# A change to a kernel

A Trainium2 kernel in Tile. Each change is traced through the code before it is run; then its result is given, and at the end why.

## The inputs

From the reference program:

~~~python
D_MODEL = 2048
BATCH = 1
SEQ = 256
DEPTH = 4
CHUNK = 64
N_MIXERS = 3
HEAD_DIM = 128
MIX_WIDTH = (3 * D_MODEL) // 4
MIX_HEADS = MIX_WIDTH // HEAD_DIM
MEM_WIDTH = D_MODEL // 4
MEM_HEADS = MEM_WIDTH // HEAD_DIM
BRANCH_WIDTH = MIX_WIDTH + MEM_WIDTH
N_MEM = 256
GMLP_GROUP = 128
Q_BLOCK = 128
DIFF_HEAD_DIM = HEAD_DIM // 2
REL_BUCKETS = 32
REL_MAX_DIST = 128
EPS = 1e-6
NEG = -1e30
A_IN = 2 * MIX_WIDTH + MEM_WIDTH + BRANCH_WIDTH
B_IN = 3 * MIX_WIDTH + MIX_HEADS + MEM_WIDTH + BRANCH_WIDTH
C_IN = 3 * MIX_WIDTH + MEM_WIDTH + BRANCH_WIDTH
N_A = (DEPTH + 2) // 3
N_B = (DEPTH + 1) // 3
N_C = DEPTH // 3
kernel_name = 'hybrid_gmlp_fox_diffattn_memory_trunk'
_drawn_inputs = setup_inputs
def setup_inputs(seed: int = 0) -> dict:
    key = jax.random.key(seed)
    it = iter(jax.random.split(key, 32))
    nrm = lambda shape, s: s * jax.random.normal(next(it), shape, jnp.float32)
    gain = lambda shape: 1.0 + 0.05 * jax.random.normal(next(it), shape, jnp.float32)
    din = D_MODEL ** -0.5
    return {
        'x': nrm((BATCH, SEQ, D_MODEL), 1.0),
        'mem': nrm((BATCH, N_MEM, D_MODEL), 1.0),
        'mem_norm_g': gain((D_MODEL,)),
        'rel_bias': nrm((REL_BUCKETS, MIX_HEADS), 0.5),
        'norm_g': gain((DEPTH, D_MODEL)),
        'w_mem_kv': nrm((DEPTH, D_MODEL, 2 * MEM_WIDTH), din),
        'mem_q_norm_g': gain((DEPTH, HEAD_DIM)),
        'mem_k_norm_g': gain((DEPTH, HEAD_DIM)),
        'w_out': nrm((DEPTH, BRANCH_WIDTH, D_MODEL), 0.5 * BRANCH_WIDTH ** -0.5),
        'a_w_in': nrm((N_A, D_MODEL, A_IN), din),
        'a_ln_g': gain((N_A, MIX_WIDTH)),
        'a_ln_b': nrm((N_A, MIX_WIDTH), 0.02),
        'a_w_s': nrm((N_A, MIX_HEADS, GMLP_GROUP, GMLP_GROUP), GMLP_GROUP ** -0.5),
        'a_b_s': 1.0 + nrm((N_A, MIX_HEADS, GMLP_GROUP), 0.1),
        'b_w_in': nrm((N_B, D_MODEL, B_IN), din),
        'b_b_f': jax.random.uniform(next(it), (N_B, MIX_HEADS), jnp.float32, 1.0, 4.0),
        'b_q_norm_g': gain((N_B, HEAD_DIM)),
        'b_k_norm_g': gain((N_B, HEAD_DIM)),
        'c_w_in': nrm((N_C, D_MODEL, C_IN), din),
        'c_q_norm_g': gain((N_C, DIFF_HEAD_DIM)),
        'c_k_norm_g': gain((N_C, DIFF_HEAD_DIM)),
        'c_lam': nrm((N_C, 4, DIFF_HEAD_DIM), 0.1),
        'c_subln_g': gain((N_C, 2 * DIFF_HEAD_DIM)),
    }
def setup_inputs(seed=0):
    import zlib
    import numpy as np
    out = dict(_drawn_inputs(seed))
    spreads = {}
    factors = {'mem_norm_g': 8.0,
     'mem_q_norm_g': 8.0,
     'mem_k_norm_g': 8.0,
     'a_ln_g': 5.528,
     'a_ln_b': 8.0,
     'b_b_f': 2.684,
     'b_q_norm_g': 8.0,
     'b_k_norm_g': 8.0,
     'c_q_norm_g': 7.012,
     'c_k_norm_g': 7.361,
     'c_subln_g': 8.0}
    for name, (base, spread) in spreads.items():
        noise = np.random.default_rng([zlib.crc32(name.encode()), seed]).standard_normal(out[name].shape)
        drawn = base * np.exp(spread * noise) if base else spread * noise
        out[name] = __import__('jax').numpy.asarray(drawn.astype(out[name].dtype))
    for name, factor in factors.items():
        out[name] = (out[name] * factor).astype(out[name].dtype)
    return out
~~~

## The kernel

This version passes the check below.

~~~python
import math
from contextlib import ExitStack
import concourse.bass as bass
import concourse.tile as tile
from concourse import mybir
from concourse._compat import with_exitstack
from concourse.masks import make_identity
F32 = mybir.dt.float32
F32R = mybir.dt.float32r
BF16 = mybir.dt.bfloat16
AF = mybir.ActivationFunctionType
ALU = mybir.AluOpType
AX = mybir.AxisListType
ET = mybir.EngineType
PSUM = bass.MemoryType.PSUM
DRAM = bass.MemoryType.DRAM
P = 128
D = 2048
S = 256
DEPTH = 4
KT = D // P
CW = 512
HD = 128
NH = 12
EPS = 1e-6
NEG = -1e30
BIG = 3.0e38
BIAS_PITCH = 512
RAW_BUFS = 4
PART_BUFS = 4
LAM_LAYER = 2
LAM_INIT = 0.8 - 0.6 * math.exp(-0.3 * LAM_LAYER)
G_MQ, G_MK, G_BQ, G_BK, G_CQ, G_CK, G_SUB = 0, 4, 8, 9, 10, 11, 12
@with_exitstack
def trunk_kernel(
    ctx: ExitStack,
    tc: tile.TileContext,
    x: bass.AP,
    x_t: bass.AP,
    mem: bass.AP,
    mem_t: bass.AP,
    gk_in: bass.AP,
    gains_in: bass.AP,
    bf_in: bass.AP,
    lam_in: bass.AP,
    bs_in: bass.AP,
    ln_in: bass.AP,
    ws_in: bass.AP,
    rel_in: bass.AP,
    onehot_in: bass.AP,
    w_kv: bass.AP,
    w_a: bass.AP,
    w_b: bass.AP,
    w_c: bass.AP,
    w_f: bass.AP,
    w_o: bass.AP,
    out: bass.AP,
):
    nc = tc.nc
    const = ctx.enter_context(tc.tile_pool(name="const", bufs=1))
    wpool = ctx.enter_context(tc.tile_pool(name="wpool", bufs=3))
    act = ctx.enter_context(tc.tile_pool(name="act", bufs=1))
    heads = ctx.enter_context(tc.tile_pool(name="heads", bufs=2))
    tmp = ctx.enter_context(tc.tile_pool(name="tmp", bufs=2))
    small = ctx.enter_context(tc.tile_pool(name="small", bufs=32))
    dram = ctx.enter_context(tc.tile_pool(name="dram", bufs=1, space=DRAM))
    ps_acc = ctx.enter_context(tc.tile_pool(name="ps_acc", bufs=4, space=PSUM))
    ps_s = ctx.enter_context(tc.tile_pool(name="ps_s", bufs=2, space=PSUM))
    ps_t = ctx.enter_context(tc.tile_pool(name="ps_t", bufs=2, space=PSUM))
    ctx.enter_context(tc.manual_schedule(engines={ET.PE, ET.Activation, ET.DVE}))
    def piece_sequence():
        seq = []
        for i in range(DEPTH):
            for n in (1, 0):
                seq.append((w_kv[i, n], range(8)))
        for i in range(DEPTH):
            src = (w_a[i // 3], w_b, w_c)[i % 3]
            for n in range(11 if i % 3 == 0 else 14):
                seq.append((src[n], range(8)))
            for n in range(4):
                seq.append((w_o[i, n], range(8) if n else (0, 1, 2, 3, 6, 7, 4, 5)))
        return [(src, kp) for src, order in seq for kp in order]
    pieces = piece_sequence()
    raws, parts = {}, {}
    state = {"slot": 0, "raw": 0, "part": 0}
    def load_until(n):
        while state["raw"] < min(n, len(pieces)):
            src, kp = pieces[state["raw"]]
            raw = wpool.tile([P, 1024], F32, tag="raw", name="raw", bufs=RAW_BUFS)
            nc.sync.dma_start(
                raw.rearrange("p (a b) -> p a b", a=2), src[:, 2 * kp : 2 * kp + 2, :]
            )
            raws[state["raw"]] = raw
            state["raw"] += 1
    def split_until(n):
        while state["part"] < min(n, len(pieces)):
            load_until(state["part"] + 1)
            raw = raws.pop(state["part"])
            hi = wpool.tile([P, 1024], F32R, tag="whi", name="whi", bufs=PART_BUFS)
            lo = wpool.tile([P, 1024], F32R, tag="wlo", name="wlo", bufs=PART_BUFS)
            nc.scalar.copy(hi, raw)
            nc.vector.tensor_sub(lo, raw, hi.bitcast(F32))
            parts[state["part"]] = (hi, lo)
            state["part"] += 1
    tasks, fresh, late = [], [], []
    def spawn(gen):
        if next(gen, tasks) is not tasks:
            fresh.append(gen)
    def tick():
        for gen in list(tasks):
            if next(gen, tasks) is tasks:
                tasks.remove(gen)
        tasks.extend(fresh)
        fresh.clear()
    def run_late():
        todo = list(late)
        late.clear()
        for fn in todo:
            fn()
    def between_slots():
        tick()
        split_until(state["slot"] + PART_BUFS)
        load_until(state["slot"] + PART_BUFS + RAW_BUFS)
        run_late()
    def chunk_product(parts_of):
        acc = [
            ps_acc.tile([P, CW], F32, tag="acc", name=f"acc{t}") for t in range(2)
        ]
        for n in range(8):
            between_slots()
            slot = state["slot"]
            kp = pieces[slot][1]
            guard = 0
            while parts_of(kp) is None:
                assert (tasks or fresh) and guard < 100
                tick()
                run_late()
                guard += 1
            xh, xl = parts_of(kp)
            hi, lo = parts.pop(slot)
            for kk in range(2):
                first = n == 0 and kk == 0
                last = n == 7 and kk == 1
                wh = hi[:, kk * CW : (kk + 1) * CW]
                wl = lo[:, kk * CW : (kk + 1) * CW]
                for t in range(2):
                    c = slice(kk * S + t * P, kk * S + (t + 1) * P)
                    nc.tensor.matmul(acc[t], xh[:, c], wh, start=first, stop=False)
                    nc.tensor.matmul(acc[t], xh[:, c], wl, start=False, stop=False)
                    nc.tensor.matmul(acc[t], xl[:, c], wh, start=False, stop=last)
            state["slot"] += 1
        return acc
    gk = const.tile([P, 5 * KT], F32, name="gk")
    nc.gpsimd.dma_start(gk, gk_in)
    def new_parts(kind, kp):
        hi = act.tile([P, 2 * S], F32R, tag=f"{kind}h{kp}", name=f"{kind}h{kp}")
        lo = act.tile([P, 2 * S], F32R, tag=f"{kind}l{kp}", name=f"{kind}l{kp}")
        return hi, lo
    def scaled_split(hi, lo, src, gcol):
        for kk in range(2):
            c = slice(kk * S, (kk + 1) * S)
            g = gk[:, gcol + kk : gcol + kk + 1]
            nc.scalar.activation(hi[:, c], src[:, c], AF.Copy, scale=g)
            nc.vector.scalar_tensor_tensor(
                lo[:, c], src[:, c], g, hi[:, c].bitcast(F32), ALU.mult, ALU.subtract
            )
    def transposed_piece(src, kind, gbase, kp, dst):
        raw = tmp.tile([P, 2 * S], F32, tag="sq", name="xraw", bufs=2)
        nc.sync.dma_start(
            raw.rearrange("p (a b) -> p a b", a=2), src[:, 2 * kp : 2 * kp + 2, :]
        )
        hi, lo = new_parts(kind, kp)
        scaled_split(hi, lo, raw, gbase + 2 * kp)
        dst[kp] = (hi, lo)
    def load_transposed(src, kind, gbase, dst):
        for kp in range(KT // 2):
            transposed_piece(src, kind, gbase, kp, dst)
            yield
    bparts, xparts = [None] * 8, [None] * 8
    transposed_piece(mem_t, "b", 4 * KT, 0, bparts)
    load_until(1)
    transposed_piece(mem_t, "b", 4 * KT, 1, bparts)
    split_until(1)
    ident = const.tile([P, P], F32, name="ident")
    make_identity(nc, ident)
    expo = const.tile([P, 16], F32, name="expo")
    nc.vector.memset(expo, -0.5)
    gains = const.tile([P, 13], F32, name="gains")
    nc.gpsimd.dma_start(gains, gains_in)
    def rsqrt_mean(dst, sums, n, width):
        nc.vector.tensor_scalar(dst, sums, 1.0 / width, EPS, ALU.mult, ALU.add)
        nc.gpsimd.tensor_tensor(dst, dst, expo[:, :n], ALU.pow)
    def finish_rms(ss, r):
        nc.vector.tensor_reduce(r, ss, AX.X, ALU.add)
        rsqrt_mean(r, r, 2, D)
    def token_rms(src, r):
        ss = small.tile([P, 2, 4], F32, tag="ss", name="ss", bufs=2)
        for n in range(5):
            if n > 0:
                for t in range(2):
                    nc.scalar.activation(
                        xo[t], xo[t], AF.Square, accum_out=ss[:, t, n - 1 : n]
                    )
            if n < 4:
                xo = []
                for t in range(2):
                    row = tmp.tile([P, CW], F32, tag="tb", name="xo", bufs=4)
                    nc.gpsimd.dma_start(
                        row, src[t * P : (t + 1) * P, n * CW : (n + 1) * CW]
                    )
                    xo.append(row)
                yield
        late.append(lambda: finish_rms(ss, r))
    def square_rows(src, rcols):
        sqs = []
        for t in range(2):
            sq = tmp.tile([P, CW], F32, tag="sq", name="sq", bufs=2)
            if rcols is None:
                nc.scalar.activation(sq, src[t], AF.Square)
            else:
                nc.scalar.activation(sq, src[t], AF.Square, scale=rcols[:, t : t + 1])
            sqs.append(sq)
        return sqs
    def norm_factors(sqs, rcols, width):
        n = CW // width
        sc = small.tile([P, 2, 8], F32, tag="sc2", name="sc", bufs=4)
        for t in range(2):
            nc.vector.tensor_reduce(
                sc[:, t, :n], sqs[t].rearrange("p (a b) -> p a b", a=n), AX.X, ALU.add
            )
        nc.vector.tensor_scalar(sc[:, :, :n], sc[:, :, :n], 1.0 / width, EPS, ALU.mult, ALU.add)
        nc.gpsimd.tensor_tensor(
            sc[:, :, :n], sc[:, :, :n], expo.rearrange("p (a b) -> p a b", a=2)[:, :, :n],
            ALU.pow,
        )
        if rcols is not None:
            for t in range(2):
                nc.gpsimd.tensor_tensor(
                    sc[:, t, :n], sc[:, t, :n], rcols[:, t : t + 1].to_broadcast([P, n]),
                    ALU.mult,
                )
        return [sc[:, t, :n] for t in range(2)]
    def times_cols(dst, src, cols, n):
        w = CW // n
        nc.vector.tensor_tensor(
            dst.rearrange("p (a b) -> p a b", a=n),
            src.rearrange("p (a b) -> p a b", a=n),
            cols.unsqueeze(2).to_broadcast([P, n, w]),
            ALU.mult,
        )
    def norm_task(acc, rcols, gain, width, dst, done=None):
        sqs = square_rows(acc, rcols)
        sc = []
        late.append(lambda: sc.extend(norm_factors(sqs, rcols, width)))
        yield
        yield
        qn = []
        for t in range(2):
            q = tmp.tile([P, CW], F32, tag="tb", name="qn", bufs=4)
            times_cols(q, acc[t], sc[t], CW // width)
            qn.append(q)
        for t in range(2):
            yield
            tb = ps_t.tile([P, 4, P], F32, tag="t", name="tb")
            for i in range(4):
                nc.tensor.transpose(tb[:, i, :], qn[t][:, i * P : (i + 1) * P], ident)
            nc.scalar.activation(dst[:, :, t * P : (t + 1) * P], tb, AF.Copy, scale=gain)
        if done:
            done()
    def scaled_rows(acc, rcols, dst):
        for t in range(2):
            nc.scalar.activation(dst[:, t, :], acc[t], AF.Copy, scale=rcols[:, t : t + 1])
    mk_d = [dram.tile([P, 4 * S], F32, name=f"mk_d{i}") for i in range(DEPTH)]
    mv_d = [dram.tile([P, 2 * CW], F32, name=f"mv_d{i}") for i in range(DEPTH)]
    r_mem = act.tile([P, 2], F32, tag="r", name="r_mem", bufs=3)
    r_x = act.tile([P, 2], F32, tag="r", name="r_x", bufs=3)
    def rest_of_mem():
        for kp in range(2, 8):
            transposed_piece(mem_t, "b", 4 * KT, kp, bparts)
            yield
    spawn(rest_of_mem())
    for i in range(DEPTH):
        acc = chunk_product(lambda kp: bparts[kp])
        vv = heads.tile([P, 2, CW], F32, tag="vv", name="mvv")
        def store_values(i=i, acc=acc, vv=vv):
            scaled_rows(acc, r_mem, vv)
            nc.gpsimd.dma_start(mv_d[i], vv.rearrange("p a b -> p (a b)"))
        if i == 0:
            def first_values():
                yield from token_rms(mem, r_mem)
                yield
                store_values()
            spawn(first_values())
        else:
            store_values()
        if i == 2:
            spawn(load_transposed(x_t, "x", 0, xparts))
        if i == 3:
            spawn(token_rms(x, r_x))
        acc = chunk_product(lambda kp: bparts[kp])
        kt = heads.tile([P, 4, S], F32, tag="kT", name="mkt")
        def store_keys(i=i, kt=kt):
            nc.gpsimd.dma_start(mk_d[i], kt.rearrange("p a b -> p (a b)"))
        spawn(norm_task(acc, r_mem, gains[:, G_MK + i : G_MK + i + 1], HD, kt, store_keys))
    ident_b = const.tile([P, P], BF16, name="ident_b")
    nc.vector.tensor_copy(ident_b, ident)
    causal = const.tile([P, P], BF16, name="causal")
    nc.gpsimd.memset(causal, 0.0)
    nc.gpsimd.affine_select(
        causal, causal, pattern=[[-1, P]], compare_op=ALU.is_ge, fill=NEG, base=0,
        channel_multiplier=1,
    )
    bf = const.tile([NH, 1], F32, name="bf")
    nc.gpsimd.dma_start(bf, bf_in)
    bs = const.tile([P, 2 * NH], F32, name="bs")
    nc.gpsimd.dma_start(bs, bs_in)
    qgains = const.tile([P, 13], F32, name="qgains")
    nc.vector.tensor_scalar_mul(qgains, gains, HD ** -0.5)
    nc.vector.tensor_scalar_mul(
        qgains[:, G_CQ : G_CQ + 1], gains[:, G_CQ : G_CQ + 1], (HD // 2) ** -0.5
    )
    subg = const.tile([P, 1], F32, name="subg")
    nc.vector.tensor_scalar_mul(subg, gains[:, G_SUB : G_SUB + 1], 1.0 - LAM_INIT)
    lam_row = const.tile([P, 4 * (HD // 2)], F32, name="lam_row")
    lam_d = lam_in[:, :]
    nc.gpsimd.dma_start(
        lam_row, bass.AP(tensor=lam_d.tensor, offset=lam_d.offset, ap=[[0, P], [1, 2 * HD]])
    )
    neg_lam = const.tile([P, 1], F32, name="neg_lam")
    rel = const.tile([32, NH], F32, name="rel")
    nc.gpsimd.dma_start(rel, rel_in)
    onehot = const.tile([32, 384], F32, name="onehot")
    nc.gpsimd.dma_start(onehot, onehot_in)
    bias_d = dram.tile([NH, P * (BIAS_PITCH + 1)], F32, name="bias_d")
    def diff_setup():
        ls = small.tile([P, 8], F32, tag="sc", name="lsum")
        pr = tmp.tile([P, CW], F32, tag="sq", name="pr", bufs=2)
        for m in range(2):
            nc.vector.tensor_mul(
                pr[:, :64], lam_row[:, m * 128 : m * 128 + 64],
                lam_row[:, m * 128 + 64 : m * 128 + 128],
            )
            nc.vector.tensor_reduce(ls[:, m : m + 1], pr[:, :64], AX.X, ALU.add)
        nc.scalar.activation(ls[:, 2:4], ls[:, :2], AF.Exp)
        nc.vector.tensor_sub(neg_lam, ls[:, 3:4], ls[:, 2:3])
        nc.vector.tensor_scalar(neg_lam, neg_lam, -LAM_INIT, None, ALU.add)
        pb = ps_s.tile([P, CW], F32, tag="s", name="pb")
        nc.tensor.matmul(pb[:NH, :384], rel, onehot, start=True, stop=True)
        wrow = tmp.tile([P, CW], F32, tag="sq", name="wrow", bufs=2)
        nc.vector.tensor_copy(wrow[:NH, :384], pb[:NH, :384])
        bd = bias_d[:, :]
        rows = bass.AP(
            tensor=bd.tensor, offset=bd.offset,
            ap=[[P * (BIAS_PITCH + 1), NH], [BIAS_PITCH + 1, P], [1, 384]],
        )
        nc.gpsimd.dma_start(rows, wrow[:NH, :384].unsqueeze(1).to_broadcast([NH, P, 384]))
    def bias_load(dst):
        bd = bias_d[:, :]
        src = bass.AP(
            tensor=bd.tensor, offset=bd.offset + P - 1,
            ap=[[BIAS_PITCH, P], [P * (BIAS_PITCH + 1), NH], [1, S]],
        )
        nc.gpsimd.dma_start(dst, src)
        nc.vector.memset(dst[:64, :, S - 64 :], NEG)
    def mem_scores(qt, mk, h, t):
        s = ps_s.tile([P, CW], F32, tag="s", name="s")
        nc.tensor.matmul(
            s[:, :S], qt[:, h, t * P : (t + 1) * P], mk[:, h * S : (h + 1) * S],
            start=True, stop=True,
        )
        st = small.tile([P, 8], F32, tag="sc", name="st")
        nc.vector.tensor_reduce(st[:, 0:1], s[:, :S], AX.X, ALU.max, negate=True)
        p = tmp.tile([P, S], F32, tag="p", name="p", bufs=4)
        late.append(
            lambda: nc.scalar.activation(
                p, s[:, :S], AF.Exp, bias=st[:, 0:1], accum_out=st[:, 1:2]
            )
        )
        return p, st, lambda: nc.vector.reciprocal(st[:, 2:3], st[:, 1:2])
    def fox_scores(qt, kt, h, hh, t, bias, cq):
        w = (t + 1) * P
        s = ps_s.tile([P, CW], F32, tag="s", name="s")
        nc.tensor.matmul(
            s[:, :w], qt[:, h, t * P : (t + 1) * P], kt[:, h, :w], start=True, stop=False
        )
        nc.tensor.matmul(s[:, t * P : w], ident_b, causal, start=False, stop=True)
        lg = tmp.tile([P, S], F32, tag="lg", name="lg")
        nc.vector.scalar_tensor_tensor(
            lg[:, :w], s[:, :w], cq[:, t, hh : hh + 1], bias[:, hh, :w],
            ALU.add, ALU.subtract,
        )
        st = small.tile([P, 8], F32, tag="sc", name="st")
        nc.vector.tensor_reduce(st[:, 0:1], lg[:, :w], AX.X, ALU.max, negate=True)
        p = tmp.tile([P, S], F32, tag="p", name="p", bufs=4)
        late.append(
            lambda: nc.scalar.activation(
                p[:, :w], lg[:, :w], AF.Exp, bias=st[:, 0:1], accum_out=st[:, 1:2]
            )
        )
        return p, st, lambda: nc.vector.reciprocal(st[:, 2:3], st[:, 1:2])
    def diff_scores(qt, kt, h, hh, t, bias):
        w = (t + 1) * P
        st = small.tile([P, 8], F32, tag="sc", name="st")
        ss = [ps_s.tile([P, CW], F32, tag="s", name=f"s{m}") for m in range(2)]
        for m in range(2):
            r = slice(64 * m, 64 * m + 64)
            nc.tensor.matmul(
                ss[m][:, :w], qt[r, h, t * P : (t + 1) * P], kt[r, h, :w],
                start=True, stop=True,
            )
        lgs = []
        for m in range(2):
            lg = tmp.tile([P, S], F32, tag="lg", name="lg")
            nc.vector.tensor_tensor_reduce(
                out=lg[:, :w], in0=ss[m][:, :w], in1=bias[:, hh, S - w :], scale=-1.0,
                scalar=BIG, op0=ALU.add, op1=ALU.min, accum_out=st[:, m : m + 1],
            )
            lgs.append(lg)
        ps = [tmp.tile([P, S], F32, tag="p", name="p", bufs=4) for m in range(2)]
        def exps():
            for m in range(2):
                nc.scalar.activation(
                    ps[m][:, :w], lgs[m][:, :w], AF.Exp, bias=st[:, m : m + 1], scale=-1.0,
                    accum_out=st[:, 2 + m : 3 + m],
                )
        def combine():
            nc.vector.reciprocal(st[:, 4:6], st[:, 2:4])
            nc.vector.tensor_mul(st[:, 5:6], st[:, 5:6], neg_lam)
            nc.vector.tensor_scalar(ps[1][:, :w], ps[1][:, :w], st[:, 5:6], None, ALU.mult)
            nc.vector.scalar_tensor_tensor(
                ps[0][:, :w], ps[0][:, :w], st[:, 4:5], ps[1][:, :w], ALU.mult, ALU.add
            )
        late.append(exps)
        return ps[0], st, combine
    def attention_task(scores, vv, finish, ready, diff=False, tiles=lambda t: t + 1):
        while not ready():
            yield
        units = [(t, h) for t in range(2) for h in range(4)]
        mo = [tmp.tile([P, CW], F32, tag="mo", name="mo", bufs=6) for t in range(2)]
        made, turned = {}, {}
        for n in range(len(units) + 3):
            if 0 <= n - 1 < len(units):
                made[n - 1][2]()
            tb = None
            if 0 <= n - 3 < len(units) or 0 <= n - 2 < len(units):
                tb = ps_t.tile([P, CW], F32, tag="t", name="tb")
            if 0 <= n - 3 < len(units):
                t, h = units[n - 3]
                pt, done_st = turned.pop(n - 3)
                f = slice(h * HD, (h + 1) * HD)
                av = tb[:, 2 * P : 2 * P + HD]
                for j in range(tiles(t)):
                    nc.tensor.matmul(
                        av, pt[:, j * P : (j + 1) * P], vv[:, j, f],
                        start=(j == 0), stop=(j == tiles(t) - 1),
                    )
            if 0 <= n - 2 < len(units):
                t, h = units[n - 2]
                p, st, _ = made.pop(n - 2)
                nk = tiles(t)
                for j in range(nk):
                    nc.tensor.transpose(
                        tb[:, j * P : (j + 1) * P], p[:, j * P : (j + 1) * P], ident
                    )
                pt = tmp.tile([P, S], F32, tag="pt", name="pt")
                nc.scalar.copy(pt[:, : nk * P], tb[:, : nk * P])
                turned[n - 2] = (pt, st)
            if n < len(units):
                made[n] = scores(*units[n])
            if 0 <= n - 3 < len(units):
                t, h = units[n - 3]
                f = slice(h * HD, (h + 1) * HD)
                if diff:
                    nc.vector.tensor_copy(mo[t][:, f], av)
                else:
                    nc.vector.tensor_scalar(mo[t][:, f], av, done_st[:, 2:3], None, ALU.mult)
            yield
            if diff and n < len(units):
                yield
        if diff:
            sqs = square_rows(mo, None)
            sc = []
            late.append(lambda: sc.extend(norm_factors(sqs, None, HD)))
            yield
            yield
            for t in range(2):
                times_cols(mo[t], mo[t], sc[t], 4)
        finish(mo)
    def gate_task(acc, rcols, mos, c, dst, pscale):
        sgs = []
        for t in range(2):
            sg = tmp.tile([P, CW], F32, tag="ta", name="sg", bufs=2)
            nc.scalar.activation(sg, acc[t], AF.Silu, scale=rcols[:, t : t + 1])
            sgs.append(sg)
        yield
        while mos[c] is None:
            yield
        br = []
        for t in range(2):
            b = tmp.tile([P, CW], F32, tag="tb", name="br", bufs=4)
            nc.vector.tensor_mul(b, mos[c][t], sgs[t])
            br.append(b)
        for j in range(2):
            yield
            kp = 2 * c + j
            tb = ps_t.tile([P, 4, P], F32, tag="t", name="tb")
            for kk in range(2):
                for t in range(2):
                    f = (2 * j + kk) * P
                    nc.tensor.transpose(tb[:, 2 * kk + t, :], br[t][:, f : f + P], ident)
            tbf = tb.rearrange("p a b -> p (a b)")
            hi, lo = new_parts("b", kp)
            if pscale is None:
                nc.scalar.copy(hi, tbf)
            else:
                nc.scalar.activation(hi, tbf, AF.Copy, scale=pscale)
            def rest(hi=hi, lo=lo, tbf=tbf):
                if pscale is None:
                    nc.vector.tensor_sub(lo, tbf, hi.bitcast(F32))
                else:
                    nc.vector.scalar_tensor_tensor(
                        lo, tbf, pscale, hi.bitcast(F32), ALU.mult, ALU.subtract
                    )
            late.append(rest)
            dst[kp] = (hi, lo)
    def gmlp_norm_task(vs, j, flag):
        lnp = []
        for c in range(3):
            for m in range(2):
                row = tmp.tile([P, CW], F32, tag="mo", name="lnp", bufs=6)
                src = ln_in[j, m : m + 1, c * CW : (c + 1) * CW]
                nc.gpsimd.dma_start(
                    row, bass.AP(tensor=src.tensor, offset=src.offset, ap=[[0, P], [1, CW]])
                )
                lnp.append(row)
        for t in range(2):
            stats = small.tile([P, 3, 6], F32, tag="bn", name="stats", bufs=2)
            for c in range(3):
                nc.vector.bn_stats(stats[:, c, :], vs[c][:, t, :])
            mv = small.tile([P, 8], F32, tag="sc", name="mv")
            nc.vector.bn_aggr(mv[:, 0:2], stats)
            nc.vector.tensor_scalar(mv[:, 1:2], mv[:, 1:2], EPS, None, ALU.add)
            nc.gpsimd.tensor_tensor(mv[:, 1:2], mv[:, 1:2], expo[:, :1], ALU.pow)
            for c in range(3):
                yield
                v = vs[c][:, t, :]
                nc.vector.tensor_scalar(
                    v, v, mv[:, 0:1], mv[:, 1:2], ALU.subtract, ALU.mult
                )
                nc.vector.tensor_mul(v, v, lnp[2 * c])
                nc.vector.tensor_add(v, v, lnp[2 * c + 1])
        flag.append(True)
    def gmlp_mix_task(acc, rcols, v, ws, c, j, mos, flag):
        us = []
        for t in range(2):
            u = tmp.tile([P, CW], F32, tag="ta", name="u", bufs=2)
            nc.scalar.activation(
                u, acc[t], AF.Gelu_apprx_tanh, scale=rcols[:, t : t + 1]
            )
            us.append(u)
        while not flag:
            yield
        yield
        res = []
        for t in range(2):
            sv = ps_s.tile([P, CW], F32, tag="s", name="sv")
            mo = tmp.tile([P, CW], F32, tag="mo", name="mo", bufs=6)
            for h in range(4):
                f = slice(h * HD, (h + 1) * HD)
                nc.tensor.matmul(
                    sv[:, f], ws[:, 4 * c + h, :], v[:, t, f], start=True, stop=True
                )
            def rest(mo=mo, sv=sv, u=us[t]):
                for h in range(4):
                    f = slice(h * HD, (h + 1) * HD)
                    b = NH * j + 4 * c + h
                    nc.vector.scalar_tensor_tensor(
                        mo[:, f], sv[:, f], bs[:, b : b + 1], u[:, f], ALU.add, ALU.mult
                    )
            late.append(rest)
            res.append(mo)
            yield
        mos[c] = res
    cum_d = dram.tile([NH, S], F32, name="cum_d")
    def forget_task(bias, cq, r, mos, flag):
        raw = tmp.tile([P, CW], F32, tag="ta", name="fraw", bufs=2)
        nf = KT * NH
        nc.gpsimd.dma_start(raw[:, :nf], w_f)
        fh = act.tile([P, nf], F32R, tag="fh", name="fh")
        fl = act.tile([P, nf], F32R, tag="fl", name="fl")
        nc.scalar.copy(fh, raw[:, :nf])
        nc.vector.tensor_sub(fl, raw[:, :nf], fh.bitcast(F32))
        yield
        yield
        while mos[3] is None:
            yield
        z = ps_s.tile([P, CW], F32, tag="s", name="z")
        for k in range(KT):
            a = xparts[k // 2][0][:, (k % 2) * S : (k % 2 + 1) * S]
            b = xparts[k // 2][1][:, (k % 2) * S : (k % 2 + 1) * S]
            wh = fh[:, k * NH : (k + 1) * NH]
            wl = fl[:, k * NH : (k + 1) * NH]
            nc.tensor.matmul(z[:NH, :S], wh, a, start=(k == 0), stop=False)
            nc.tensor.matmul(z[:NH, :S], wh, b, start=False, stop=False)
            nc.tensor.matmul(z[:NH, :S], wl, a, start=False, stop=(k == KT - 1))
            if k % 4 == 3:
                yield
        rt = ps_s.tile([P, CW], F32, tag="s", name="rt")
        for t in range(2):
            nc.tensor.matmul(
                rt[:NH, t * P : (t + 1) * P], r[:, t : t + 1].to_broadcast([P, NH]), ident,
                start=True, stop=True,
            )
        f = tmp.tile([P, CW], F32, tag="ta", name="f", bufs=2)
        e = tmp.tile([P, CW], F32, tag="ta", name="e", bufs=2)
        fz, fm = f[:NH, :S], f[:NH, S:]
        ea, ec = e[:NH, :S], e[:NH, S:]
        nc.vector.tensor_copy(ea, rt[:NH, :S])
        nc.vector.tensor_mul(fz, z[:NH, :S], ea)
        nc.vector.tensor_scalar(fz, fz, bf, None, ALU.add)
        yield
        nc.scalar.activation(ea, fz, AF.Abs)
        nc.scalar.activation(ea, ea, AF.Exp, scale=-1.0)
        nc.scalar.activation(ea, ea, AF.Ln, bias=1.0)
        yield
        nc.vector.tensor_scalar(fm, fz, 0.0, None, ALU.min)
        nc.vector.tensor_sub(fm, fm, ea)
        nc.vector.memset(fz, 1.0)
        nc.vector.tensor_tensor_scan(ec, fz, fm, 0.0, ALU.mult, ALU.add)
        nc.gpsimd.dma_start(cum_d, ec)
        cd = cum_d[:, :]
        nc.gpsimd.dma_start(
            bias, bass.AP(tensor=cd.tensor, offset=cd.offset, ap=[[0, P], [S, NH], [1, S]])
        )
        for _ in range(4):
            yield
        tb = ps_t.tile([P, 4, P], F32, tag="t", name="tb")
        for t in range(2):
            nc.tensor.transpose(
                tb[:, t, :NH], ec[:, t * P : (t + 1) * P], ident[:NH, :NH]
            )
        nc.vector.tensor_copy(cq, tb[:, :2, :NH])
        flag.append(True)
    x_d = [
        [[dram.tile([P, CW], F32, name=f"x_d{i}_{n}_{t}") for t in range(2)] for n in range(4)]
        for i in range(DEPTH - 1)
    ]
    def old_rows(i, n):
        res = []
        for t in range(2):
            rows, cols = slice(t * P, (t + 1) * P), slice(n * CW, (n + 1) * CW)
            xo = tmp.tile([P, CW], F32, tag="xo", name="xo", bufs=2)
            nc.gpsimd.dma_start(xo, x[rows, cols] if i == 0 else x_d[i - 1][n][t])
            res.append(xo)
        return res
    def residual_task(acc, i, n, xo, ss, r_next):
        last = i == DEPTH - 1
        xn = []
        for t in range(2):
            rows, cols = slice(t * P, (t + 1) * P), slice(n * CW, (n + 1) * CW)
            xt = tmp.tile([P, CW], F32, tag="tb", name="xn", bufs=4)
            nc.vector.tensor_add(xt, acc[t], xo[t])
            if last:
                nc.sync.dma_start(out[rows, cols], xt)
                continue
            nc.gpsimd.dma_start(x_d[i][n][t], xt)
            xn.append(xt)
        if last:
            return
        def squares():
            for t in range(2):
                sq = tmp.tile([P, CW], F32, tag="sq", name="sq", bufs=2)
                nc.scalar.activation(sq, xn[t], AF.Square, accum_out=ss[:, t, n : n + 1])
        late.append(squares)
        for jj in range(2):
            yield
            kp = 2 * n + jj
            tb = ps_t.tile([P, 4, P], F32, tag="t", name="tb")
            for kk in range(2):
                for t in range(2):
                    f = (2 * jj + kk) * P
                    nc.tensor.transpose(tb[:, 2 * kk + t, :], xn[t][:, f : f + P], ident)
            hi, lo = new_parts("x", kp)
            scaled_split(hi, lo, tb.rearrange("p a b -> p (a b)"), KT * (i + 1) + 2 * kp)
            xparts[kp] = (hi, lo)
        if n == 3:
            finish_rms(ss, r_next)
    for i in range(DEPTH):
        kind, j = i % 3, i // 3
        mk = act.tile([P, 4 * S], F32, tag="mk", name="mk")
        mv = act.tile([P, 2, CW], F32, tag="mv", name="mv")
        nc.gpsimd.dma_start(mk, mk_d[i])
        nc.gpsimd.dma_start(mv.rearrange("p a b -> p (a b)"), mv_d[i])
        mos = [None] * 4
        mixer_scale = subg if kind == 2 else None
        bnext = [None] * 8
        def product():
            return chunk_product(lambda kp: xparts[kp])
        def gate(c):
            acc = product()
            spawn(gate_task(acc, r_x, mos, c, bnext, mixer_scale if c < 3 else None))
        def memory():
            acc = product()
            qt = heads.tile([P, 4, S], F32, tag="qT", name="mqt")
            flag = []
            spawn(
                norm_task(
                    acc, r_x, qgains[:, G_MQ + i : G_MQ + i + 1], HD, qt,
                    lambda: flag.append(True),
                )
            )
            def finish(mo):
                mos[3] = mo
            spawn(
                attention_task(
                    lambda t, h: mem_scores(qt, mk, h, t), mv, finish, lambda: flag,
                    tiles=lambda t: 2,
                )
            )
        if kind == 0:
            ws = act.tile([P, NH, P], F32, tag="bias", name="ws")
            nc.gpsimd.dma_start(ws, ws_in[j])
            nc.vector.memset(ws[64:, :, :64], 0.0)
            vs, flag = [], []
            for c in range(3):
                acc = product()
                v = heads.tile([P, 2, CW], F32, tag=("kT", "kT", "vv")[c], name=f"v{c}")
                for t in range(2):
                    nc.scalar.activation(
                        v[:, t, :], acc[t], AF.Gelu_apprx_tanh, scale=r_x[:, t : t + 1]
                    )
                vs.append(v)
            spawn(gmlp_norm_task(vs, j, flag))
            memory()
            for c in range(3):
                acc = product()
                spawn(gmlp_mix_task(acc, r_x, vs[c], ws, c, j, mos, flag))
                if c == 2 and i == 0:
                    diff_setup()
                gate(c)
                if c == 1:
                    gate(3)
        else:
            memory()
            bias = act.tile([P, NH, S], F32, tag="bias", name="bias")
            fflag = []
            if kind == 1:
                cq = act.tile([P, 2, NH], F32, tag="cq", name="cq")
            else:
                bias_load(bias)
                fflag.append(True)
            width = HD if kind == 1 else HD // 2
            gq, gkc = (G_BQ, G_BK) if kind == 1 else (G_CQ, G_CK)
            for c in range(3):
                ready = []
                acc = product()
                qt = heads.tile([P, 4, S], F32, tag="qT", name="qt")
                spawn(norm_task(acc, r_x, qgains[:, gq : gq + 1], width, qt))
                acc = product()
                kt = heads.tile([P, 4, S], F32, tag="kT", name="kt")
                spawn(
                    norm_task(
                        acc, r_x, gains[:, gkc : gkc + 1], width, kt,
                        lambda ready=ready: ready.append(True),
                    )
                )
                if kind == 1 and c == 0:
                    spawn(forget_task(bias, cq, r_x, mos, fflag))
                acc = product()
                vv = heads.tile([P, 2, CW], F32, tag="vv", name="vv")
                scaled_rows(acc, r_x, vv)
                def finish(mo, c=c):
                    mos[c] = mo
                if kind == 1:
                    sc = lambda t, h, qt=qt, kt=kt, c=c: fox_scores(
                        qt, kt, h, 4 * c + h, t, bias, cq
                    )
                else:
                    sc = lambda t, h, qt=qt, kt=kt, c=c: diff_scores(
                        qt, kt, h, 4 * c + h, t, bias
                    )
                spawn(
                    attention_task(
                        sc, vv, finish, lambda ready=ready: ready and fflag,
                        diff=kind == 2,
                    )
                )
                if c == 1:
                    gate(3)
            for c in range(3):
                gate(c)
        r_next = act.tile([P, 2], F32, tag="r", name="r_x", bufs=3)
        ss = small.tile([P, 2, 4], F32, tag="ss", name="ss", bufs=2)
        for n in range(4):
            xo = old_rows(i, n)
            acc = chunk_product(lambda kp: bnext[kp])
            spawn(residual_task(acc, i, n, xo, ss, r_next))
        r_x = r_next
def _tiles(w, starts):
    import numpy as np
    res = np.empty((len(starts), P, KT, CW), w.dtype)
    for n, s in enumerate(starts):
        res[n] = w[:, s : s + CW].reshape(KT, P, CW).transpose(1, 0, 2)
    return res
def _by_partition(a):
    import numpy as np
    return np.ascontiguousarray(a.reshape(KT, P, -1).transpose(1, 0, 2))
def _onehot():
    import numpy as np
    limits = [1, 2, 3, 4, 5, 6, 7, 8, 12, 16, 23, 32, 46, 64, 91]
    res = np.zeros((32, 384), np.float32)
    for m in range(383):
        rel = m - 255
        b = sum(abs(rel) >= v for v in limits)
        res[b + (16 if rel > 0 else 0), m] = 1.0
    return res
def kernel(**inputs):
    import numpy as np
    import concourse.bacc as _bacc
    from concourse.bass_utils import run_bass_kernel_spmd as _run
    g = {k: np.asarray(v) for k, v in inputs.items()}
    x, mem = g["x"][0], g["mem"][0]
    mixw = NH * HD
    col = lambda a: a.reshape(-1, 1)
    twice = lambda a: np.concatenate([a, a])
    gains = [g["mem_q_norm_g"][i] for i in range(DEPTH)]
    gains += [g["mem_k_norm_g"][i] for i in range(DEPTH)]
    gains += [g["b_q_norm_g"][0], g["b_k_norm_g"][0]]
    gains += [twice(g["c_q_norm_g"][0]), twice(g["c_k_norm_g"][0]), g["c_subln_g"][0]]
    gk = [g["norm_g"][i] for i in range(DEPTH)] + [g["mem_norm_g"]]
    u, v, mq, gt = 0, mixw, 2 * mixw, 2 * mixw + CW
    order_a = [v, v + 512, v + 1024, mq, u, gt, u + 512, gt + 512, gt + 1536, u + 1024, gt + 1024]
    def order_qkv(mq):
        gt = mq + CW
        q, k, v = 0, mixw, 2 * mixw
        res = [mq, q, k, v, q + 512, k + 512, v + 512, gt + 1536, q + 1024, k + 1024, v + 1024]
        return res + [gt, gt + 512, gt + 1024]
    wf = g["b_w_in"][0][:, 3 * mixw : 3 * mixw + NH]
    feeds = [
        ("x", x),
        ("x_t", _by_partition(x.T)),
        ("mem", mem),
        ("mem_t", _by_partition(mem.T)),
        ("gk", np.concatenate([a.reshape(KT, P).T for a in gk], axis=1)),
        ("gains", np.stack(gains, axis=1)),
        ("b_f", col(g["b_b_f"][0])),
        ("lam", g["c_lam"][0]),
        ("b_s", g["a_b_s"].transpose(2, 0, 1).reshape(P, 2 * NH)),
        ("ln", np.stack([g["a_ln_g"], g["a_ln_b"]], axis=1)),
        ("w_s", g["a_w_s"].transpose(0, 3, 1, 2)),
        ("rel_bias", g["rel_bias"]),
        ("onehot", _onehot()),
        ("w_kv", np.stack([_tiles(g["w_mem_kv"][i], [0, CW]) for i in range(DEPTH)])),
        ("w_a", np.stack([_tiles(g["a_w_in"][j], order_a) for j in range(2)])),
        ("w_b", _tiles(g["b_w_in"][0], order_qkv(3 * mixw + NH))),
        ("w_c", _tiles(g["c_w_in"][0], order_qkv(3 * mixw))),
        ("w_f", _by_partition(wf).reshape(P, KT * NH)),
        ("w_o", np.stack([_tiles(g["w_out"][i], [n * CW for n in range(4)]) for i in range(DEPTH)])),
    ]
    nc = _bacc.Bacc("TRN2", target_bir_lowering=False, num_devices=1)
    arrays, args = {}, []
    for name, a in feeds:
        a = np.ascontiguousarray(a)
        arrays[f"in_{name}_dram"] = a
        args.append(
            nc.dram_tensor(
                f"in_{name}_dram", a.shape, mybir.dt.from_np(a.dtype), kind="ExternalInput"
            ).ap()
        )
    args.append(nc.dram_tensor("out_dram", (S, D), F32, kind="ExternalOutput").ap())
    with tile.TileContext(nc) as tc:
        trunk_kernel(tc, *args)
    r = _run(nc, [arrays], core_ids=[0])
    return r.results[0]["out_dram"].reshape(1, S, D)
~~~

## The check

Each version is built for the chip and then run in the instruction-level simulator with its race detector on. The run must end, and the outputs must be finite and agree with the reference within bounds. A version can fail by a data race, a semaphore race, a deadlock, NaN or inf, wrong values, a read of memory that it has not written, or a refusal by the build. The simulator fills memory that was never written with NaN and refuses most reads of bytes that still belong to an earlier tile. Tile gives a tile its slot at its first write; tiles of one tag take their slots in the order in which the code first writes them, while other ready work may be reordered; a deadlock over slots is found when the kernel is built.

## Change 1, to the kernel above

~~~diff
--- before.py
+++ after.py
@@ -67,7 +67,7 @@
     ps_acc = ctx.enter_context(tc.tile_pool(name="ps_acc", bufs=4, space=PSUM))
     ps_s = ctx.enter_context(tc.tile_pool(name="ps_s", bufs=2, space=PSUM))
     ps_t = ctx.enter_context(tc.tile_pool(name="ps_t", bufs=2, space=PSUM))
-    ctx.enter_context(tc.manual_schedule(engines={ET.PE, ET.Activation, ET.DVE}))
+    ctx.enter_context(tc.manual_schedule(engines={ET.PE, ET.Activation, ET.DVE, ET.Pool, ET.SP}))
     def piece_sequence():
         seq = []
         for i in range(DEPTH):
@@ -151,7 +151,6 @@
             state["slot"] += 1
         return acc
     gk = const.tile([P, 5 * KT], F32, name="gk")
-    nc.gpsimd.dma_start(gk, gk_in)
     def new_parts(kind, kp):
         hi = act.tile([P, 2 * S], F32R, tag=f"{kind}h{kp}", name=f"{kind}h{kp}")
         lo = act.tile([P, 2 * S], F32R, tag=f"{kind}l{kp}", name=f"{kind}l{kp}")
@@ -164,23 +163,34 @@
             nc.vector.scalar_tensor_tensor(
                 lo[:, c], src[:, c], g, hi[:, c].bitcast(F32), ALU.mult, ALU.subtract
             )
-    def transposed_piece(src, kind, gbase, kp, dst):
+    def transposed_load(src, kp):
         raw = tmp.tile([P, 2 * S], F32, tag="sq", name="xraw", bufs=2)
         nc.sync.dma_start(
             raw.rearrange("p (a b) -> p a b", a=2), src[:, 2 * kp : 2 * kp + 2, :]
         )
+        return raw
+    def transposed_split(raw, kind, gbase, kp, dst):
         hi, lo = new_parts(kind, kp)
         scaled_split(hi, lo, raw, gbase + 2 * kp)
         dst[kp] = (hi, lo)
-    def load_transposed(src, kind, gbase, dst):
-        for kp in range(KT // 2):
-            transposed_piece(src, kind, gbase, kp, dst)
-            yield
+    def load_transposed(src, kind, gbase, dst, start=0):
+        raw = None
+        for kp in range(start, KT // 2 + 1):
+            if raw is not None:
+                transposed_split(raw, kind, gbase, kp - 1, dst)
+            if kp < KT // 2:
+                raw = transposed_load(src, kp)
+                yield
     bparts, xparts = [None] * 8, [None] * 8
-    transposed_piece(mem_t, "b", 4 * KT, 0, bparts)
-    load_until(1)
-    transposed_piece(mem_t, "b", 4 * KT, 1, bparts)
-    split_until(1)
+    early = 3
+    raw = transposed_load(mem_t, 0)
+    nc.sync.dma_start(gk, gk_in)
+    for kp in range(early):
+        load_until(kp + 1)
+        transposed_split(raw, "b", 4 * KT, kp, bparts)
+        if kp + 1 < early:
+            raw = transposed_load(mem_t, kp + 1)
+        split_until(kp + 1)
     ident = const.tile([P, P], F32, name="ident")
     make_identity(nc, ident)
     expo = const.tile([P, 16], F32, name="expo")
@@ -205,7 +215,7 @@
                 xo = []
                 for t in range(2):
                     row = tmp.tile([P, CW], F32, tag="tb", name="xo", bufs=4)
-                    nc.gpsimd.dma_start(
+                    nc.sync.dma_start(
                         row, src[t * P : (t + 1) * P, n * CW : (n + 1) * CW]
                     )
                     xo.append(row)
@@ -274,11 +284,7 @@
     mv_d = [dram.tile([P, 2 * CW], F32, name=f"mv_d{i}") for i in range(DEPTH)]
     r_mem = act.tile([P, 2], F32, tag="r", name="r_mem", bufs=3)
     r_x = act.tile([P, 2], F32, tag="r", name="r_x", bufs=3)
-    def rest_of_mem():
-        for kp in range(2, 8):
-            transposed_piece(mem_t, "b", 4 * KT, kp, bparts)
-            yield
-    spawn(rest_of_mem())
+    spawn(load_transposed(mem_t, "b", 4 * KT, bparts, early))
     for i in range(DEPTH):
         acc = chunk_product(lambda kp: bparts[kp])
         vv = heads.tile([P, 2, CW], F32, tag="vv", name="mvv")
~~~

### Trace

1. The hunks in order.
 - `manual_schedule` gains `ET.Pool` and `ET.SP`; no buffer changes.
 - The `gk` load leaves the Pool queue at its old place.
 - `transposed_piece` splits into `transposed_load` (an SP DMA into a `tmp` tile, tag "sq", bufs=2) and `transposed_split` (new parts, two ACT and two DVE instructions). `load_transposed` becomes a one-deep prefetch with a `start` argument.
 - The prologue handles three pieces of `mem_t` in place of two, and `gk` is loaded on SP.
 - The row loads of `token_rms` (tag "tb", bufs=4) move from Pool to SP.
 - `rest_of_mem` gives way to `load_transposed(mem_t, ..., early)`.

2. New names: who writes `gk` before its first read? `nc.sync.dma_start(gk, gk_in)` stands before the loop whose first `transposed_split` reads `gk[:, gcol + kk : ...]`. The read depends on a tracked write, and the destination is SBUF from DRAM with equal dtype, which SP may move. This closes.

3. Prologue by hand.
 - raw0 goes into "sq", then `gk`.
 - kp=0: weight raw 0 is loaded, xraw0 is split, xraw1 is loaded, `split_until(1)` runs.
 - kp=1: weight raw 1, split of xraw1, load of xraw2, `split_until(2)`.
 - kp=2: weight raw 2, split of xraw2, no load, `split_until(3)`.

 Three "whi"/"wlo" pairs are written against `PART_BUFS = 4`, and xraw2 reuses the slot of xraw0, whose four readers stand earlier. No slot is wanted before its readers are written.

4. Weight stream with SP in order. At slot s, `split_until(s + 4)` emits the reads of raw up to s+3, then `load_until(s + 8)` writes raw up to s+7. Raw s+7 needs the slot of raw s+3, already read in the code. Part s+3 needs the slot of part s-1, whose matmuls were written in the previous slot. SP order agrees with the data order here.

5. `spawn(load_transposed(mem_t, "b", 4 * KT, bparts, early))` with start 3. At spawn, kp=3 loads xraw3 and yields; the generator lands in `fresh`. In the first product, n=0 ticks an empty `tasks` and moves it over. n=1: split 3, load 4. n=2: split 4, load 5. n=3: split 5, load 6. n=4: split 6, load 7. n=5: kp=8, split 7, end. Product slot n needs `bparts[n]`: n=3 needs piece 3, ready since n=1; n=7 needs piece 7, ready since n=5. No other "sq" tile is created in that window, since the first `norm_task` is spawned only after the second product. This instance is sound.

6. `token_rms` on SP: two rows are loaded per step and squared in place at the next step before the next two loads. Four "tb" slots hold this. For i=0 it starts after the first product and ends at n=4 of the second one, before `norm_task` makes its `qn` tiles. For i=3 it starts after the first product of i=3; the `norm_task` of i=2 has run out by n=4 of that product. No "tb" conflict.

7. The second use: `spawn(load_transposed(x_t, "x", 0, xparts))` at i == 2, after the first product and before the second. Question: is a raw tile still unread when other "sq" tiles get written?
 - Spawn: kp=0 loads xraw0, yield, into `fresh`.
 - Second product, n=0: `tick` finds it in `fresh`, only moves it over.
 - n=1: split 0, load 1. n=2: split 1, load 2. n=4: split 3, load 4.
 - n=7: split 6, load 7, yield.

 The guard loop adds no ticks, because `bparts` has long been full. So when `chunk_product` returns, xraw7 has been written by SP and its readers (kp=8) are not yet in the code.

8. Directly after comes `spawn(norm_task(acc, r_mem, ...))`, and `spawn` runs the first step at once. `square_rows` creates two tiles with `tag="sq", name="sq", bufs=2` and writes each with `nc.scalar.activation(sq, src[t], AF.Square, ...)`. Slots of "sq":
 - xraw6 is fully read by the split at n=7, so its slot is free and takes sq for t=0.
 - xraw7 holds the other slot.
 - sq for t=1 needs one of the two: that of xraw7 or that of sq t=0.

9. Who releases those? xraw7 is read by `scaled_split`: ACT `activation(hi...)` and DVE `scalar_tensor_tensor`, emitted in the next `tick`, at n=0 of the first product of i=3. Those ACT instructions come after the Square for t=1 in the code. ACT is in the `manual_schedule` set, so its instructions keep code order: the Square waits for a slot whose release needs an ACT instruction behind it.

10. Could the sq t=0 slot come free instead? Its reader is `tensor_reduce(sc[:, t, :n], sqs[t]...)` in `norm_factors`, run from `late` in that same n=0 `between_slots`, after `tick`. On DVE, also in code order, it stands behind the `scalar_tensor_tensor` of piece 7, which reads `hi` from the blocked ACT instruction. So that release also waits behind the blocked Square, and both ways close a cycle.

11. Could the old code do this? Its `transposed_piece` wrote the tile and its readers in one step, so no raw tile was left unread across a yield. The new prefetch makes the tile live across it. The last load at n=7 falls exactly in the gap between products, since eight pieces starting at spawn take n=1 to n=7 for loads 1 to 7 and one more tick for the last split.

12. Other places under in-order Pool, briefly. `bias` in `forget_task` follows the matmuls on `ws` in code; the "mo" rows in `gmlp_norm_task` follow the previous layer's readers; the `pow` operations follow their DVE producers. Nothing found there. The listing does not show the body of `manual_schedule`; that it holds code order is read from its name and its use.

13. Weighing: the step 8 cycle is independent of timing, as it rests on code order on ACT and DVE and two slots of "sq". Slot allocation is resolved at build, so the forecast is a deadlock found when the kernel is built, met ahead of any value error.

Verdict before the run: it deadlocks (chance of passing: 5 in 100).

### Result

The version deadlocked.

~~~text
DeadlockException: Deadlock detected!
Tile sq_1232 (needed by I-1233, InstActivation from kernel.py::231) is waiting for a slot of tag 'sq' (without tag= or offset=, a tile's tag is its name) of pool 'tmp' (bufs=2); all of that tag's slots are held by sq_1230, xraw_1209.
Tile raw_1246 (needed by I-1247, InstDMACopy from kernel.py::90) is waiting for a slot of tag 'raw' (without tag= or offset=, a tile's tag is its name) of pool 'wpool' (bufs=4); all of that tag's slots are held by raw_1137, raw_1163, raw_1189, raw_1215.
If the tiles on a line above must be live at the same time, raise bufs= for their tag or give some of them another tag.
  line 877, in kernel: with tile.TileContext(nc) as tc:
~~~

## Trying a fix

Steps 8 to 10 found it: sq_1232, wanted by I-1233, is the second Square's tile; sq_1230 is the first's, xraw_1209 the unread piece 7. The raw_1246 line follows: the splits that release its four holders stand behind that Square. Tag "xo" is idle until `old_rows`.

~~~diff
--- before.py
+++ after.py
@@ -165,5 +165,5 @@
             )
     def transposed_load(src, kp):
-        raw = tmp.tile([P, 2 * S], F32, tag="sq", name="xraw", bufs=2)
+        raw = tmp.tile([P, 2 * S], F32, tag="xo", name="xraw", bufs=2)
         nc.sync.dma_start(
             raw.rearrange("p (a b) -> p a b", a=2), src[:, 2 * kp : 2 * kp + 2, :]
~~~

The Squares no longer share slots with the prefetched piece. The "xo" tag has the same 2 KiB size and two buffers, so SBUF does not grow. Each xraw is split before the next load, and piece 7 is split in the first product of i=3, well before `old_rows`. The count closes; the remaining risk is a hidden ordering fault or race from holding Pool and SP to code order. Chance of passing: 85 in 100.

The patched version passed the check.

The run confirms that the build now orders every instruction and that the check passes with Pool and SP still in the ordered set; the patched version was not run on a chip. The patch cures the fault for the check. It gives up no line of the prefetch, and both loaders go through the patched line, so no second place needs mending. The single run does not prove the other hunks one by one.

## Why change 1 failed

The slot of a tile that has readers is released only once those readers have run. On an ordered queue, a write must not wait for a slot whose reader stands behind it, or whose reader waits for an instruction that does, as the reduce of the first Square's tile does here. The code order that `manual_schedule` holds and the two slots of "sq" make this case. In the passing kernel `transposed_piece` wrote load and readers in one step, so no raw tile stayed unread across a yield.

On a chip. The build stops while the instructions are being ordered, so no program exists and nothing reaches a chip.

The trace in hindsight. Steps 7 to 10 hold and decided the case. Step 12 read the meaning of `manual_schedule` from its name; the deadlock supports code order on ACT. Its brief clearing of the Pool places was not traced in detail, but the patched version retains those lines and passes. The trace did not foresee the stalled weight load in the message's second line; step 4 counted the raw slots correctly, yet only for an ACT queue that moves.

To carry over. When a load is split from its readers by a yield for prefetching, count the slots of its tag while the generator is suspended. Check whether any code written before the pending readers, such as a first step that `spawn` runs at once, needs more slots of that tag than are free, and whether the write that must wait holds those readers back on an ordered engine.
